# A change to a kernel

A Trainium2 kernel in Tile. Each change is traced through the code before it is run; then its result is given, and at the end why.

## The inputs

From the reference program:

~~~python
D_MODEL = 1024
BATCH = 1
SEQ = 256
DEPTH = 2
HEAD_DIM = 128
HEADS_PER_GROUP = 4
ATT_GROUPS = ((128, 1), (512, 4), (2048, 16))
N_GROUPS = len(ATT_GROUPS)
ATT_WIDTH = N_GROUPS * HEADS_PER_GROUP * HEAD_DIM
ATT_OUT = HEADS_PER_GROUP * HEAD_DIM
ROPE_DIM = HEAD_DIM // 4
ROPE_THETA = 500000.0
NEG_INF = -1e30
HYENA_WIDTH = D_MODEL
HYENA_ORDER = 2
SHORT_CONV = 3
FILTER_EMB = 33
FILTER_HIDDEN = 64
FILTER_INIT_SCALE = 0.05
DECAY_TARGET = 1e-2
FAST_DECAY_PCT = 0.3
SLOW_DECAY_PCT = 1.5
IN_WIDTH = 3 * ATT_WIDTH + 3 * HYENA_WIDTH
N_BRANCH = 2
D_FF = ((8 * D_MODEL // 3 + 255) // 256) * 256
RMS_EPS = 1e-6
kernel_name = "hybrid_dilated_attn_hyena_block"
_drawn_inputs = setup_inputs
def setup_inputs(seed: int = 0) -> dict:
    key = jax.random.key(seed)
    ks = jax.random.split(key, 24)
    def nrm(k, shape, scale):
        return jax.random.normal(k, shape, jnp.float32) * scale
    def gain(k):
        return 1.0 + nrm(k, (DEPTH, D_MODEL), 0.05)
    return {
        "x": nrm(ks[0], (BATCH, SEQ, D_MODEL), 1.0),
        "norm_mix_pre": gain(ks[1]),
        "norm_mix_post": gain(ks[2]),
        "norm_ffn_pre": gain(ks[3]),
        "norm_ffn_post": gain(ks[4]),
        "w_in": nrm(ks[5], (DEPTH, D_MODEL, IN_WIDTH), D_MODEL ** -0.5),
        "conv_w": nrm(ks[6], (DEPTH, SHORT_CONV, 3 * HYENA_WIDTH), SHORT_CONV ** -0.5),
        "conv_b": nrm(ks[7], (DEPTH, 3 * HYENA_WIDTH), 0.02),
        "filt_w1": nrm(ks[8], (DEPTH, FILTER_EMB, FILTER_HIDDEN), FILTER_EMB ** -0.5),
        "filt_b1": nrm(ks[9], (DEPTH, FILTER_HIDDEN), 0.02),
        "filt_freq1": 1.0 + nrm(ks[10], (DEPTH, FILTER_HIDDEN), 0.1),
        "filt_w2": nrm(ks[11], (DEPTH, FILTER_HIDDEN, FILTER_HIDDEN), FILTER_HIDDEN ** -0.5),
        "filt_b2": nrm(ks[12], (DEPTH, FILTER_HIDDEN), 0.02),
        "filt_freq2": 1.0 + nrm(ks[13], (DEPTH, FILTER_HIDDEN), 0.1),
        "filt_w3": nrm(ks[14], (DEPTH, FILTER_HIDDEN, 2 * HYENA_ORDER * HYENA_WIDTH),
                       FILTER_HIDDEN ** -0.5 * FILTER_INIT_SCALE),
        "hyena_bias": nrm(ks[15], (DEPTH, HYENA_ORDER, HYENA_WIDTH), 1.0),
        "w_o_attn": nrm(ks[16], (DEPTH, ATT_OUT, D_MODEL), ATT_OUT ** -0.5),
        "w_o_hyena": nrm(ks[17], (DEPTH, HYENA_WIDTH, D_MODEL), HYENA_WIDTH ** -0.5),
        "w_gate": nrm(ks[18], (DEPTH, D_MODEL, N_BRANCH * D_MODEL), D_MODEL ** -0.5),
        "b_gate": nrm(ks[19], (DEPTH, N_BRANCH * D_MODEL), 0.02),
        "w_out": nrm(ks[20], (DEPTH, D_MODEL, D_MODEL), D_MODEL ** -0.5),
        "w_gate_up": nrm(ks[21], (DEPTH, D_MODEL, 2 * D_FF), D_MODEL ** -0.5),
        "w_down": nrm(ks[22], (DEPTH, D_FF, D_MODEL), D_FF ** -0.5),
    }
def setup_inputs(seed=0):
    import zlib
    import numpy as np
    out = dict(_drawn_inputs(seed))
    spreads = {}
    factors = {'filt_b1': 6.18, 'filt_b2': 6.686, 'filt_freq2': 2.792, 'b_gate': 5.531}
    for name, (base, spread) in spreads.items():
        noise = np.random.default_rng([zlib.crc32(name.encode()), seed]).standard_normal(out[name].shape)
        drawn = base * np.exp(spread * noise) if base else spread * noise
        out[name] = __import__('jax').numpy.asarray(drawn.astype(out[name].dtype))
    for name, factor in factors.items():
        out[name] = (out[name] * factor).astype(out[name].dtype)
    return out
~~~

## The kernel

This version passes the check below.

~~~python
import math
import numpy as np
import concourse.bass as bass
from concourse import mybir
from concourse.masks import make_identity
F32 = mybir.dt.float32
F32R = mybir.dt.float32r
BF16 = mybir.dt.bfloat16
AF = mybir.ActivationFunctionType
OP = mybir.AluOpType
PSUM = bass.MemoryType.PSUM
P = 128
D = 1024
L = 256
DEPTH = 2
KT = D // P
D_FF = 2816
NF = D_FF // P
SCALE = 128 ** -0.5
EPS = 1e-6
MAGIC = 1.5 * 2.0 ** 23
POOL_LO = 5
PC_H, PC_G, PC_OH, PC_OA, PC_OUT, PC_GU, PC_DN = 0, 24, 40, 48, 52, 60, 104
N_PIECES = 126
def trunk(tc, nc, a, out):
    import contextlib
    from collections import deque
    es = contextlib.ExitStack()
    with es:
        es.enter_context(tc.manual_schedule(engines={mybir.EngineType.PE}))
        pool = lambda name, bufs=1, **kw: es.enter_context(tc.tile_pool(name=name, bufs=bufs, **kw))
        cst = pool("cst")
        wp = pool("wp")
        big = pool("big")
        sm = pool("sm")
        ps = pool("ps", space=PSUM)
        def acc():
            return ps.tile([P, 512], F32, tag="ps", bufs=8, name="acc")
        pst = psm = acc
        def bigt(dt=F32, name="big"):
            return big.tile([P, 1024], dt, tag="big", bufs=17, name=name)
        def t512(name):
            return sm.tile([P, 512], F32, tag="t512", bufs=7, name=name)
        def r512(name):
            return sm.tile([P, 512], F32R, tag="r512", bufs=8, name=name)
        def f256(name, dt=F32):
            return sm.tile([P, L], dt, tag="f256", bufs=4, name=name)
        def s1(name):
            return sm.tile([P, 1], F32, tag="s1", bufs=12, name=name)
        def mm(o, lT, r, start, stop):
            nc.tensor.matmul(o, lT, r, start=start, stop=stop)
        def mm3(o, lh, ll, rh, rl, start, stop):
            mm(o, lh, rh, start, False)
            mm(o, lh, rl, False, False)
            mm(o, ll, rh, False, stop)
        def hi_of(o, i):
            nc.scalar.activation(o, i, AF.Copy)
        def lo_of(o, i, h, eng=None):
            (eng or nc.vector).tensor_tensor(o, i, h, op=OP.subtract)
        vtt = nc.vector.tensor_tensor
        ptt = nc.gpsimd.tensor_tensor
        stt = nc.vector.scalar_tensor_tensor
        active, queue = [], deque()
        def tick(most=2):
            while queue and len(active) < most:
                active.append(queue.popleft())
            for g in list(active):
                if next(g, "end") == "end":
                    active.remove(g)
        def drain():
            while active or queue:
                tick()
        TAIL = 6
        START = 6
        def order():
            for l in range(DEPTH):
                for p in range(24):
                    yield a["wq"][l, p], 768, "big" if p in (2, 4) else "wp"
                for p in range(PC_H, PC_OH):
                    yield a["wa"][l, p], 1024, "wp"
                for p in range(24, 48):
                    yield a["wq"][l, p], 768, "wp"
                for p in range(PC_OH, N_PIECES):
                    k = p - PC_OUT
                    w = "big" if 2 <= k < 5 or (l == 1 and 16 <= p - PC_DN < 19) else "wp"
                    yield a["wa"][l, p], 1024, w
        source = order()
        ready = deque()
        count = [0]
        def prefetch():
            nxt = next(source, None)
            if nxt is None:
                return
            src, n, where = nxt
            raw = wp.tile([P, 1024], F32, tag="raw", bufs=3, name="raw")
            nc.sync.dma_start(raw[:, :n], src)
            if where == "big":
                h, lo = bigt(F32R, name="whi"), bigt(F32R, name="wlo")
            else:
                h = wp.tile([P, 1024], F32R, tag="hi", bufs=5, name="whi")
                lo = wp.tile([P, 1024], F32R, tag="lo", bufs=5, name="wlo")
            hi_of(h[:, :n], raw[:, :n])
            count[0] += 1
            lo_of(lo[:, :n], raw[:, :n], h[:, :n], nc.gpsimd if POOL_LO and count[0] % POOL_LO == 0 else None)
            ready.append((h, lo))
        def piece():
            while len(ready) < 3:
                n = len(ready)
                prefetch()
                if len(ready) == n:
                    break
            return ready.popleft()
        X = [cst.tile([P, D], F32, name=f"X{i}") for i in range(2)]
        for i in range(2):
            nc.sync.dma_start(X[i], a["x"][i * P:(i + 1) * P, :])
        ident = cst.tile([P, P], F32, name="ident")
        make_identity(nc, ident)
        mh = cst.tile([P, 1], F32, name="mh")
        nc.vector.memset(mh, -0.5)
        rope = cst.tile([P, 2, 2, 48], F32, name="rope")
        mask = cst.tile([P, 2, 512], BF16, name="mask")
        cw = cst.tile([P, DEPTH, 24, 4], F32, name="cw")
        bgt = cst.tile([P, DEPTH, 16], F32, name="bgt")
        fpar = cst.tile([P, DEPTH, 4], F32, name="fpar")
        fc = bigt(name="fc")
        zT = fc[0:33, 0:256]
        fw1 = fc[0:33, 256:384].rearrange("p (l a) -> p l a", l=DEPTH)
        fw2 = fc[0:64, 384:640].rearrange("p (l a) -> p l a", l=DEPTH)
        dft_h = cst.tile([P, 4, P], F32R, name="dft_h")
        dft_l = cst.tile([P, 4, P], F32R, name="dft_l")
        inv = cst.tile([P, 4, P], F32, name="inv")
        gst = [cst.tile([P, 2, P], F32R, name=f"gst{l}") for l in range(DEPTH)]
        def load_filter_consts():
            nc.sync.dma_start(zT, a["zT"])
            nc.sync.dma_start(fw1, a["fw1"])
            nc.sync.dma_start(fw2, a["fw2"])
            nc.sync.dma_start(fpar, a["fpar"])
            nc.sync.dma_start(bgt, a["bg"])
        def load_consts():
            nc.sync.dma_start(cw, a["cw"])
            nc.sync.dma_start(inv, a["dft"][:, 512:1024].rearrange("p (a b) -> p a b", a=4))
            t = t512("dftraw")
            nc.sync.dma_start(t, a["dft"][:, 0:512])
            hv, lv = (x[:, :, :].rearrange("p a b -> p (a b)") for x in (dft_h, dft_l))
            hi_of(hv, t)
            lo_of(lv, t, hv)
            nc.sync.dma_start(rope, a["rope"])
            t = bigt(name="mask32")
            nc.sync.dma_start(t, a["mask"].rearrange("p a b -> p (a b)"))
            nc.gpsimd.tensor_copy(mask[:, :, :].rearrange("p a b -> p (a b)"), t)
        def sine(o, pre, n, par, c0):
            arg = f256("arg")[:n]
            nc.vector.tensor_scalar(arg, pre, par[:n, c0:c0 + 1], par[:n, c0 + 1:c0 + 2], op0=OP.add, op1=OP.mult)
            k = f256("kk")[:n]
            nc.vector.tensor_scalar(k, arg, 1.0 / (2 * math.pi), MAGIC, op0=OP.mult, op1=OP.add)
            nc.vector.tensor_scalar(k, k, MAGIC, None, op0=OP.subtract)
            c1 = 6.28125
            c2 = math.floor((2 * math.pi - c1) * 2 ** 21) / 2 ** 21
            c3 = 2 * math.pi - c1 - c2
            for c in (c1, c2, c3):
                stt(arg, k, -c, arg, op0=OP.mult, op1=OP.add)
            nc.vector.tensor_scalar(arg, arg, math.pi, -math.pi, op0=OP.min, op1=OP.max)
            nc.scalar.activation(o, arg, AF.Sin)
        def filter_mlp(l):
            p1 = psm()
            mm(p1[:64, :L], fw1[:, l, :], zT, True, True)
            h1 = f256("h1")[:64]
            sine(h1, p1[:64, :L], 64, fpar[:, l, :], 0)
            yield
            yield
            yield
            p2 = psm()
            mm(p2[:, :L], fw2[:, l, :], h1, True, True)
            g = f256("g")
            sine(g, p2[:, :L], P, fpar[:, l, :], 2)
            gh = f256("gh", F32R)
            hi_of(gh, g)
            gv = gst[l][:, :, :].rearrange("p a b -> p (a b)")
            hi_of(gv[0:64], g[0:64])
            lo_of(gv[64:128], g[64:128], gh[64:128])
            yield
            yield
        def new_filter(l):
            K = [[[bigt(name=f"K{v}{j}{h}") for h in range(2)] for j in range(2)] for v in range(2)]
            fd = bigt(F32R, name="fd")
            def consts():
                t = t512("dftraw")
                nc.sync.dma_start(t, a["dft"][:, 1024:1536])
                hi_of(fd[:, 0:512], t)
                lo_of(fd[:, 512:1024], t, fd[:, 0:512])
                return
                yield
            return K, [consts()] + [filter_chunk(l, v, cc, K, fd) for cc in range(4) for v in range(2)]
        def filter_chunk(l, v, cc, K, fd):
            w = t512("w3")
            nc.sync.dma_start(w, a["w3"][l, v, cc])
            dec = sm.tile([P, 2, 256], F32, tag="dec", bufs=1, name="dec")
            nc.sync.dma_start(dec, a["dec"][cc])
            bb = sm.tile([P, 256], F32, tag="bb", bufs=1, name="bb")
            nc.sync.dma_start(bb, a["hyb"][l, v, cc * 256:(cc + 1) * 256].partition_broadcast(P))
            sd = t512("sd")
            ptt(sd[:, 0:256], w[:, 0:256], w[:, 256:512], op=OP.add)
            ptt(sd[:, 256:512], w[:, 0:256], w[:, 256:512], op=OP.subtract)
            sh, sl = r512("sh"), r512("sl")
            hi_of(sh, sd)
            lo_of(sl[:64], sd[:64], sh[:64], nc.gpsimd)
            yield
            yield
            Dh, Dl = [], []
            for e in range(2):
                h = psm()
                mm(h, gst[l][:, e, :], sh, True, False)
                mm(h, gst[l][0:64, e, :], sl[0:64], False, True)
                d = t512("dd")
                for q in range(2):
                    vtt(d[:, q * 256:(q + 1) * 256], h[:, q * 256:(q + 1) * 256], dec[:, e, :], op=OP.mult)
                dh, dl = r512("dh"), r512("dl")
                hi_of(dh, d)
                lo_of(dl, d, dh)
                Dh.append(dh)
                Dl.append(dl)
            yield
            yield
            hh, cq = cc // 2, cc % 2
            for s in range(2):
                z = psm()
                for e in range(2):
                    b = (2 * s + e) * P
                    mm3(z[:, e * 256:(e + 1) * 256], fd[:, b:b + P], fd[:, 512 + b:512 + b + P],
                        Dh[e][:, s * 256:(s + 1) * 256], Dl[e][:, s * 256:(s + 1) * 256], True, True)
                ev = f256("ev")
                if s == 0:
                    vtt(ev, z[:, 0:256], bb, op=OP.add)
                else:
                    nc.scalar.activation(ev, z[:, 0:256], AF.Copy)
                k0 = K[v][0][hh][:, cq * 512 + s * 256: cq * 512 + s * 256 + 256]
                k1 = K[v][1][hh][:, cq * 512 + s * 256: cq * 512 + s * 256 + 256]
                vtt(k0, z[:, 256:512], ev, op=OP.add)
                if s == 0:
                    vtt(k1, ev, z[:, 256:512], op=OP.subtract)
                else:
                    vtt(k1, z[:, 256:512], ev, op=OP.subtract)
            yield
        def gain(l, n):
            g = bigt(name="gain")
            nc.sync.dma_start(g, a["gains"][l, n].partition_broadcast(P))
            return g
        def rstd_of(halves):
            ss = sm.tile([P, 2], F32, tag="s2", bufs=4, name="ss")
            for h in range(2):
                jk = sm.tile([P, 512], BF16, tag="junk", bufs=1, name="jk")
                nc.scalar.activation(jk, halves[h], AF.Square, scale=D ** -0.5, accum_out=ss[:, h:h + 1])
            v, r = s1("nv"), s1("nr")
            nc.gpsimd.tensor_scalar(v, ss[:, 0:1], ss[:, 1:2], EPS, op0=OP.add, op1=OP.add)
            ptt(r, v, mh, op=OP.pow)
            return r
        HALF = [slice(0, 512), slice(512, 1024)]
        def post_norm(i, g, banks):
            with tc.high_priority():
                t = [t512("pn") for h in range(2)]
                r = rstd_of(banks)
                for h in range(2):
                    vtt(t[h], banks[h], g[:, HALF[h]], op=OP.mult)
                for h in range(2):
                    stt(X[i][:, HALF[h]], t[h], r, X[i][:, HALF[h]], op0=OP.mult, op1=OP.add)
        def pre_norm(i, g):
            with tc.high_priority():
                r = rstd_of([X[i][:, s] for s in HALF])
                u = bigt(name="u")
                for s in HALF:
                    stt(u[:, s], X[i][:, s], r, g[:, s], op0=OP.mult, op1=OP.mult)
            return u
        def to_cols(i, u, U):
            UH, UL = U
            with tc.high_priority():
                for h in range(2):
                    t = pst()
                    for q in range(4):
                        nc.tensor.transpose(t[:, q * P:(q + 1) * P], u[:, h * 512 + q * P: h * 512 + (q + 1) * P],
                                            ident)
                    uh = UH[:, i, 4 * h:4 * h + 4, :].rearrange("p a b -> p (a b)")
                    ul = UL[:, i, 4 * h:4 * h + 4, :].rearrange("p a b -> p (a b)")
                    hi_of(uh, t)
                    lo_of(ul, t, uh)
        def new_U():
            return (cst.tile([P, 2, KT, P], F32R, tag="UH", name="UH"),
                    cst.tile([P, 2, KT, P], F32R, tag="UL", name="UL"))
        def col_proj(U):
            UH, UL = U
            wh, wl = piece()
            o = acc()[:, :L]
            for k in range(KT):
                s = slice(k * P, (k + 1) * P)
                mm3(o, wh[:, s], wl[:, s], UH[:, :, k, :], UL[:, :, k, :], k == 0, k == KT - 1)
            return o
        def rows_of(U, o, i, pc, kk, n):
            UH, UL = U
            for k in range(2):
                kt = 2 * kk + k
                w = slice(k * n, (k + 1) * n)
                mm3(o[:, :n], UH[:, i, kt, :], UL[:, i, kt, :], pc[0][:, w], pc[1][:, w], kt == 0, kt == KT - 1)
        def row_proj(l, n, left, mid, late=()):
            banks = [[acc() for h in range(2)] for i in range(2)]
            def part(k, i, pc, lr, hs=(0, 1)):
                for h in hs:
                    mm3(banks[i][h], lr[0][:, i * P:(i + 1) * P], lr[1][:, i * P:(i + 1) * P],
                        pc[0][:, HALF[h]], pc[1][:, HALF[h]], k == 0, k == n - 1)
            held = []
            nt = mid[0]
            for k in range(n):
                pc, lr = piece(), left(k)
                part(k, 0, pc, lr)
                if k < n - nt:
                    part(k, 1, pc, lr)
                    tick()
                else:
                    held.append((k, pc, lr))
            g, g2 = gain(l, mid[1]), gain(*mid[2]) if mid[2] else None
            post_norm(0, g, banks[0])
            us = [pre_norm(0, g2)] if g2 else None
            queue.extend(late)
            for h in range(2):
                for k, pc, lr in held:
                    part(k, 1, pc, lr, (h,))
                    if late:
                        tick()
            post_norm(1, g, banks[1])
            if g2:
                us.append(pre_norm(1, g2))
            return us
        def ct(T, c, n=1):
            return T[c // 4][:, (c % 4) * L:(c % 4 + n) * L]
        def fold(z):
            f = z.rearrange("p c (r a) -> p c r a", r=4)[:, :, :, 0:32]
            b = z[:, :, ::-1].rearrange("p c (r a) -> p c r a", r=4)[:, :, :, 0:32]
            return f, b
        def conv(v, cc, z, xg, K):
            f, b = fold(z)
            eo = sm.tile([P, 2, 2, P], F32, tag="t512", bufs=7, name="eo")
            ptt(eo[:, 0].rearrange("p c (r a) -> p c r a", r=4), f, b, op=OP.add)
            ptt(eo[:, 1].rearrange("p c (r a) -> p c r a", r=4), f, b, op=OP.subtract)
            yield
            yield
            t = pst()
            for q in range(4):
                nc.tensor.transpose(t[:, q * P:(q + 1) * P], eo[:, q // 2, q % 2, :], ident)
            nh, nl = r512("nh"), r512("nl")
            hi_of(nh, t)
            lo_of(nl, t, nh)
            yield
            Y = []
            for j in range(2):
                zz = psm()
                for s in range(2):
                    mm3(zz[:, s * 256:(s + 1) * 256], dft_h[:, 2 * s + j, :], dft_l[:, 2 * s + j, :],
                        nh[:, s * 256:(s + 1) * 256], nl[:, s * 256:(s + 1) * 256], True, True)
                Kt = K[v][j][cc // 2][:, (cc % 2) * 512:(cc % 2) * 512 + 512]
                t1, t2 = t512("t1"), t512("t2")
                vtt(t1, zz, Kt, op=OP.mult)
                vtt(t2[:, 0:256], zz[:, 0:256], Kt[:, 256:512], op=OP.mult)
                vtt(t2[:, 256:512], zz[:, 256:512], Kt[:, 0:256], op=OP.mult)
                ptt(t1[:, 0:256], t1[:, 0:256], t1[:, 256:512], op=OP.subtract)
                ptt(t1[:, 256:512], t2[:, 0:256], t2[:, 256:512], op=OP.add)
                Y.append(t1)
            yield
            yield
            pq = psm()
            for c in range(2):
                for s in range(2):
                    w = slice(s * 256 + c * P, s * 256 + (c + 1) * P)
                    for j in range(2):
                        mm(pq[:, w], Y[j][:, w], inv[:, 2 * s + j, :], j == 0, j == 1)
            pe = f256("pe")
            nc.scalar.activation(pe, pq[:, 0:256], AF.Copy)
            ys = t512("ys")
            vtt(ys[:, 0:256], pq[:, 256:512], pe, op=OP.add)
            vtt(ys[:, 256:512], pe, pq[:, 256:512], op=OP.subtract)
            f, b = fold(xg)
            for q, w in enumerate((f, b)):
                ptt(w, w, ys[:, q * 256:(q + 1) * 256].rearrange("p (c r a) -> p c r a", c=2, r=4), op=OP.mult)
            yield
            yield
        def shortconv(l, y, u, c):
            w = [cw[:, l, c, q:q + 1] for q in range(4)]
            nc.scalar.activation(y, u, AF.Identity, bias=w[3], scale=w[1])
            stt(y[:, 64:256], u[:, 0:192], w[0], y[:, 64:256], op0=OP.mult, op1=OP.add)
            stt(y[:, 0:192], u[:, 64:256], w[2], y[:, 0:192], op0=OP.mult, op1=OP.add)
            stt(y[:, 1:64], u[:, 192:255], w[0], y[:, 1:64], op0=OP.mult, op1=OP.add)
            stt(y[:, 192:255], u[:, 1:64], w[2], y[:, 192:255], op0=OP.mult, op1=OP.add)
        def rotary(xq, i):
            xq = xq.rearrange("p (h d) -> p h d", d=P)
            x1, x2 = xq[:, :, 0:16], xq[:, :, 16:32]
            cs, sn = (rope[:, i, q, :].rearrange("p (h d) -> p h d", d=16) for q in range(2))
            rt = sm.tile([P, 4, 48], F32, tag="rt", bufs=2, name="rt")
            v4 = [rt[:, q, :].rearrange("p (h d) -> p h d", d=16) for q in range(4)]
            ptt(v4[0], x1, cs, op=OP.mult)
            ptt(v4[1], x2, sn, op=OP.mult)
            ptt(v4[2], x2, cs, op=OP.mult)
            ptt(v4[3], x1, sn, op=OP.mult)
            ptt(x1, v4[0], v4[1], op=OP.subtract)
            ptt(x2, v4[2], v4[3], op=OP.add)
        def attend(s, qk, vt, OT):
            GG = [bigt(name="G") for _ in range(2)]
            G = [GG[0][:, 0:512], GG[0][:, 512:1024], GG[1][:, 0:512]]
            for g in range(3):
                t = pst()
                for q in range(4):
                    j, i = q // 2, q % 2
                    nc.tensor.transpose(t[:, q * P:(q + 1) * P], qk[i][:, j * 384 + g * P: j * 384 + (g + 1) * P],
                                        ident)
                if g < 2:
                    nc.scalar.activation(G[g], t, AF.Copy)
                else:
                    nc.vector.tensor_copy(G[g], t)
                if g:
                    yield
            S = bigt(name="S")
            for i in range(2):
                sp = psm()
                mm(sp[:, 0:256], G[0][:, i * P:(i + 1) * P], G[0][:, 256:512], True, True)
                for g in (1, 2):
                    mm(sp[:, P + g * P:2 * P + g * P], G[g][:, i * P:(i + 1) * P],
                       G[g][:, 256 + i * P:256 + (i + 1) * P], True, True)
                Si = S[:, HALF[i]]
                mx, nm, den, rd = s1("mx"), s1("nm"), s1("den"), s1("rd")
                nc.vector.tensor_tensor_reduce(out=Si, in0=sp, in1=mask[:, i, :], scale=1.0, scalar=-3.0e38,
                                               op0=OP.add, op1=OP.max, accum_out=mx)
                nc.gpsimd.tensor_scalar(nm, mx, -SCALE, None, op0=OP.mult)
                nc.scalar.activation(Si, Si, AF.Exp, bias=nm, scale=SCALE, accum_out=den)
                nc.vector.reciprocal(rd, den)
                nc.vector.tensor_scalar(Si, Si, rd, None, op0=OP.mult)
            yield
            yield
            yield
            PT = bigt(name="PT")
            for i in range(2):
                t = pst()
                for q in range(4):
                    nc.tensor.transpose(t[:, q * P:(q + 1) * P], S[:, i * 512 + q * P:i * 512 + (q + 1) * P], ident)
                if i:
                    nc.scalar.activation(PT[:, HALF[i]], t, AF.Copy)
                else:
                    nc.vector.tensor_copy(PT[:, HALF[i]], t)
            yield
            op = psm()
            for i in range(2):
                for b in range(4):
                    kt = b if b < 2 else i
                    g = 0 if b < 2 else b - 1
                    w = slice(kt * 384 + g * P, kt * 384 + (g + 1) * P)
                    mm(op[:, i * P:(i + 1) * P], vt[:, w], PT[:, i * 512 + b * P:i * 512 + (b + 1) * P], b == 0, b == 3)
            w = slice(s * L, (s + 1) * L)
            hi_of(OT[0][:, w], op[:, :L])
            lo_of(OT[1][:, w], op[:, :L], OT[0][:, w])
            yield
        def qkv_out(j, i, o, qk, vt):
            if j < 2:
                w = slice(j * 384, (j + 1) * 384)
                nc.scalar.activation(qk[i][:, w], o[:, :384], AF.Copy)
                rotary(qk[i][:, w], i)
            else:
                nc.scalar.activation(vt[:, i * 384:(i + 1) * 384], o[:, :384], AF.Copy)
        def mixer(l, us, K):
            U = new_U()
            qk = [bigt(name="qk") for i in range(2)]
            o = [[acc() for i in range(2)] for j in range(2)]
            pcs = []
            to_cols(0, us[0], U)
            for n in range(START):
                pcs.append(piece())
                if n == START - 2:
                    to_cols(1, us[1], U)
                rows_of(U, o[n // 4][0], 0, pcs[n], n % 4, 384)
                tick()
            for n in range(START):
                rows_of(U, o[n // 4][1], 1, pcs[n], n % 4, 384)
                tick()
            for n in range(START, 8):
                pc = piece()
                for i in range(2):
                    rows_of(U, o[n // 4][i], i, pc, n % 4, 384)
                tick()
            for j in range(2):
                for i in range(2):
                    qkv_out(j, i, o[j][i], qk, None)
            OT = bigt(F32R, name="OTH"), bigt(F32R, name="OTL")
            def slot(s, qk, then=None):
                vt = bigt(name="vt")
                for j in range(3) if s else (2,):
                    if j == 2 and then:
                        drain()
                        then()
                    o = [acc() for i in range(2)]
                    for kk in range(4):
                        pc = piece()
                        for i in range(2):
                            rows_of(U, o[i], i, pc, kk, 384)
                        if kk < 3:
                            tick()
                    for i in range(2):
                        qkv_out(j, i, o[i], qk, vt)
                    tick()
                return attend(s, qk, vt, OT)
            queue.append(slot(0, qk))
            queue.append(slot(1, [bigt(name="qk") for i in range(2)]))
            X1 = [bigt(name="X1") for h in range(2)]
            X2 = [bigt(name="X2") for h in range(2)]
            for cc in range(4):
                hv = t512("hv")
                for T, c0 in ((None, 0), (X1, 8), (X2, 16)):
                    for q in range(2):
                        c = 2 * cc + q
                        shortconv(l, ct(T, c) if T else hv[:, q * L:(q + 1) * L], col_proj(U), c0 + c)
                        tick()
                x1c, x2c = (ct(T, 2 * cc, 2).rearrange("p (c n) -> p c n", c=2) for T in (X1, X2))
                hvc = hv[:, :].rearrange("p (c n) -> p c n", c=2)
                def both(cc=cc, hvc=hvc, x1c=x1c, x2c=x2c):
                    yield from conv(0, cc, hvc, x1c, K)
                    yield from conv(1, cc, x1c, x2c, K)
                queue.append(both())
            GT = [bigt(name="GT") for h in range(4)]
            for c in range(16):
                nc.scalar.activation(ct(GT, c), col_proj(U), AF.Sigmoid, bias=bgt[:, l, c:c + 1])
                tick()
            ZH, ZL = [], []
            def z_split():
                for h in range(2):
                    zh, zl = bigt(F32R, name="zh"), bigt(F32R, name="zl")
                    hi_of(zh, X2[h])
                    lo_of(zl, X2[h], zh)
                    ZH.append(zh)
                    ZL.append(zl)
            for s in (2, 3):
                att = slot(s, [bigt(name="qk") for i in range(2)], z_split if s == 3 else None)
                if s == 2:
                    drain()
                queue.append(att)
            for c in range(8):
                wh, wl = piece()
                o = acc()
                for k in range(KT):
                    s = slice(k * P, (k + 1) * P)
                    mm3(o[:, :L], wh[:, s], wl[:, s], ct(ZH, k), ct(ZL, k), k == 0, k == KT - 1)
                vtt(ct(GT, 8 + c), ct(GT, 8 + c), o[:, :L], op=OP.mult)
                tick()
            drain()
            MH = [bigt(F32R, name="MH") for h in range(2)]
            ML = [bigt(F32R, name="ML") for h in range(2)]
            for c in range(8):
                if c % 2 == 0:
                    wh, wl = piece()
                o = acc()
                for k in range(4):
                    s = slice((c % 2) * 512 + k * P, (c % 2) * 512 + (k + 1) * P)
                    mm3(o[:, :L], wh[:, s], wl[:, s], ct([OT[0]], k), ct([OT[1]], k), k == 0, k == 3)
                g0 = ct(GT, c)
                vtt(g0, g0, o[:, :L], op=OP.mult)
                vtt(g0, g0, ct(GT, 8 + c), op=OP.add)
                hi_of(ct(MH, c), g0)
                lo_of(ct(ML, c), g0, ct(MH, c))
            return row_proj(l, KT, lambda k: (ct(MH, k), ct(ML, k)), (TAIL, 1, (l, 2)))
        def ffn(l, us, late):
            U = new_U()
            HF = [bigt(name="HF") for f in range(6)]
            o = [acc() for i in range(2)]
            pcs = []
            hn = t512("hn")
            for i in range(2):
                to_cols(i, us[i], U)
                for n in range(4):
                    if i == 0:
                        pcs.append(piece())
                    rows_of(U, o[i], i, pcs[n], n, 512)
                sl = f256("silu")
                nc.scalar.activation(sl, o[i][:, 0:256], AF.Silu)
                vtt(hn[:, i * 256:(i + 1) * 256], o[i][:, 256:512], sl, op=OP.mult)
            def first():
                yield
                t = pst()
                for q in range(4):
                    f, i = q // 2, q % 2
                    nc.tensor.transpose(t[:, q * P:(q + 1) * P], hn[:, i * 256 + f * P:i * 256 + (f + 1) * P], ident)
                nc.scalar.activation(HF[0][:, 0:512], t, AF.Copy)
                yield
            queue.appendleft(first())
            for f in range(2, NF):
                oa, ob = col_proj(U), col_proj(U)
                sl = f256("silu")
                nc.scalar.activation(sl, oa, AF.Silu)
                vtt(ct(HF, f), ob, sl, op=OP.mult)
                tick()
            def left(f):
                hs = r512("hs") if l + 1 == DEPTH and f % 2 else sm.tile([P, 512], F32R, tag="hs", bufs=5, name="hs")
                hi_of(hs[:, :L], ct(HF, f))
                lo_of(hs[:, L:], ct(HF, f), hs[:, :L])
                return hs[:, :L], hs[:, L:]
            return row_proj(l, NF, left, (3, 3, (l + 1, 0)) if l + 1 < DEPTH else (TAIL, 3, None),
                            late)
        g = gain(0, 0)
        us = [pre_norm(i, g) for i in range(2)]
        for _ in range(3):
            prefetch()
        load_filter_consts()
        queue.extend(filter_mlp(l) for l in range(DEPTH))
        K, jobs = new_filter(0)
        queue.extend(jobs)
        load_consts()
        for l in range(DEPTH):
            us = mixer(l, us, K)
            if l + 1 < DEPTH:
                K, jobs = new_filter(l + 1)
                queue.extend(jobs[:-2])
                jobs = jobs[-2:]
            us = ffn(l, us, jobs)
            jobs = []
        for i in range(2):
            nc.sync.dma_start(out[i * P:(i + 1) * P, :], X[i])
PERM = 4 * (np.arange(L) % 64) + np.arange(L) // 64
def _tables():
    c = {}
    inv = (np.float32(500000.0) ** (-np.arange(0, 32, 2, dtype=np.float32) / np.float32(32))).astype(np.float32)
    ang = PERM.astype(np.float32)[:, None] * inv[None, :]
    rope = np.stack([np.cos(ang), np.sin(ang)], 1).astype(np.float32)
    rope = np.tile(rope, (1, 1, 3)).reshape(2, P, 2, 48).transpose(1, 0, 2, 3)
    c["rope"] = np.ascontiguousarray(rope)
    mask = np.full((P, 2, 512), -1e30, np.float32)
    for i in range(2):
        tq = PERM[i * P:(i + 1) * P][:, None]
        ok0 = np.abs(tq - PERM[None, :]) <= 64
        tk = PERM[i * P:(i + 1) * P][None, :]
        ok1 = (tq % 4 == tk % 4) & (np.abs(tq - tk) <= 256)
        ok2 = (tq % 16 == tk % 16) & (np.abs(tq - tk) <= 1024)
        mask[:, i, :][np.concatenate([ok0, ok1, ok2], 1)] = 0.0
    c["mask"] = mask
    m = np.arange(P)
    n = 4 * (m % 32) + m // 32
    freq = 2 * np.pi * (np.arange(256) + 0.5) / 512
    fr = [freq[:P], freq[255 - m]]
    blocks = []
    for fn in (np.cos, np.sin):
        for j in range(2):
            blocks.append(fn((n[:, None] - 127.5) * fr[j][None, :]))
    for fn in (np.cos, np.sin):
        for j in range(2):
            blocks.append(fn(fr[j][:, None] * (n[None, :] - 127.5)) / 256)
    for fn in (np.cos, np.sin):
        for e in range(2):
            blocks.append(fn((2 * m[:, None] + e) * freq[None, :P]))
    c["dft"] = np.concatenate(blocks, 1).astype(np.float32)
    t = np.linspace(0.0, 1.0, L, dtype=np.float32)[:, None]
    w = (2.0 * np.pi * np.arange(L, dtype=np.float32)[:, None] / L).astype(np.float32)
    f = np.linspace(1e-4, 15, 16, dtype=np.float32)[None, :]
    z = np.concatenate([t, np.cos(f * w), -np.sin(f * w)], -1).astype(np.float32)
    eo = np.concatenate([np.arange(0, L, 2), np.arange(1, L, 2)])
    c["zT"] = np.ascontiguousarray(z[eo].T)
    deltas = np.linspace(math.log(1e-2) / 1.5, math.log(1e-2) / 0.3, D, dtype=np.float32)
    dec = np.exp(-t * np.abs(deltas)[None, :]).astype(np.float32)[eo]
    c["dec"] = np.ascontiguousarray(dec.reshape(2, P, 4, 256).transpose(2, 1, 0, 3))
    return c
def _col_pieces(w):
    k, n = w.shape
    return w.reshape(k // P, P, n // P, P).transpose(2, 1, 0, 3).reshape(n // P, P, k)
def _pack(i):
    d = _tables()
    d["x"] = np.ascontiguousarray(i["x"][0][PERM])
    d["gains"] = np.stack([i["norm_mix_pre"], i["norm_mix_post"], i["norm_ffn_pre"], i["norm_ffn_post"]], 1)
    wa = np.empty((DEPTH, N_PIECES, P, 1024), np.float32)
    wq = np.empty((DEPTH, 48, P, 768), np.float32)
    for l in range(DEPTH):
        win = i["w_in"][l]
        hv, x1, x2 = (_col_pieces(win[:, 4608 + q * D:4608 + (q + 1) * D]) for q in range(3))
        for cc in range(4):
            c = slice(2 * cc, 2 * cc + 2)
            wa[l, PC_H + 6 * cc:PC_H + 6 * cc + 6] = np.concatenate([hv[c], x1[c], x2[c]])
        wa[l, PC_G:PC_G + 16] = _col_pieces(i["w_gate"][l])
        wa[l, PC_OH:PC_OH + 8] = _col_pieces(i["w_o_hyena"][l])
        wa[l, PC_OA:PC_OA + 4] = _col_pieces(i["w_o_attn"][l]).reshape(4, 2, P, 512).transpose(0, 2, 1, 3).reshape(
            4, P, 1024)
        wa[l, PC_OUT:PC_OUT + 8] = i["w_out"][l].reshape(8, P, D)
        gu = i["w_gate_up"][l].reshape(D, 2, D_FF)
        wa[l, PC_GU:PC_GU + 4] = gu[:, :, :256].reshape(4, 2, P, 512).transpose(0, 2, 1, 3).reshape(4, P, 1024)
        for q in range(2):
            wa[l, PC_GU + 4 + q:PC_GU + 44:2] = _col_pieces(gu[:, q, 256:])
        wa[l, PC_DN:PC_DN + NF] = i["w_down"][l].reshape(NF, P, D)
        q = win[:, :4608].reshape(4, 2, P, 3, 3, 4, P)
        wq[l] = q.transpose(5, 3, 0, 2, 1, 4, 6).reshape(48, P, 768)
    d["wa"], d["wq"] = wa, wq
    cwb = np.concatenate([i["conv_w"], i["conv_b"][:, None, :]], 1)
    d["cw"] = np.ascontiguousarray(cwb.reshape(DEPTH, 4, 24, P).transpose(3, 0, 2, 1))
    d["bg"] = np.ascontiguousarray(i["b_gate"].reshape(DEPTH, 16, P).transpose(2, 0, 1))
    fp = np.stack([i["filt_b1"], i["filt_freq1"], i["filt_b2"], i["filt_freq2"]], -1)
    d["fpar"] = np.ascontiguousarray(np.concatenate([fp, fp], 1).transpose(1, 0, 2))
    d["fw1"] = np.ascontiguousarray(i["filt_w1"].transpose(1, 0, 2))
    w2 = i["filt_w2"]
    d["fw2"] = np.ascontiguousarray(np.concatenate([w2, w2], 2).transpose(1, 0, 2))
    w3 = i["filt_w3"].reshape(DEPTH, 64, 2, 2, 4, 256).transpose(0, 2, 4, 1, 3, 5)
    w3 = w3.reshape(DEPTH, 2, 4, 64, 512)
    d["w3"] = np.ascontiguousarray(np.concatenate([w3, w3], 3))
    d["hyb"] = i["hyena_bias"]
    return d
_OUT_SHAPE = (L, D)
def kernel(**inputs):
    import concourse.bacc as _bacc
    import concourse.tile as _tile
    from concourse.bass_utils import run_bass_kernel_spmd as _run
    arrays = {k: np.ascontiguousarray(v) for k, v in _pack({k: np.asarray(v) for k, v in inputs.items()}).items()}
    nc = _bacc.Bacc("TRN2", target_bir_lowering=False, num_devices=1)
    feeds, aps = {}, {}
    for name, v in arrays.items():
        feeds[f"in_{name}_dram"] = v
        aps[name] = nc.dram_tensor(f"in_{name}_dram", v.shape, mybir.dt.from_np(v.dtype), kind="ExternalInput").ap()
    out = nc.dram_tensor("out_0_dram", _OUT_SHAPE, F32, kind="ExternalOutput").ap()
    with _tile.TileContext(nc, schedule_with_timeline_sim=True) as tc:
        trunk(tc, nc, aps, out)
    r = _run(nc, [feeds], core_ids=[0])
    y = r.results[0]["out_0_dram"]
    res = np.empty((1, L, D), np.float32)
    res[0, PERM] = y
    return res
~~~

## The check

Each version is built for the chip and then run in the instruction-level simulator with its race detector on. The run must end, and the outputs must be finite and agree with the reference within bounds. A version can fail by a data race, a semaphore race, a deadlock, NaN or inf, wrong values, a read of memory that it has not written, or a refusal by the build. The simulator fills memory that was never written with NaN and refuses most reads of bytes that still belong to an earlier tile. Tile gives a tile its slot at its first write; tiles of one tag take their slots in the order in which the code first writes them, while other ready work may be reordered; a deadlock over slots is found when the kernel is built.

## Change 1, to the kernel above

~~~diff
--- before.py
+++ after.py
@@ -20,6 +20,7 @@
 EPS = 1e-6
 MAGIC = 1.5 * 2.0 ** 23
 POOL_LO = 5
+URGENT = 2500
 PC_H, PC_G, PC_OH, PC_OA, PC_OUT, PC_GU, PC_DN = 0, 24, 40, 48, 52, 60, 104
 N_PIECES = 126
 def trunk(tc, nc, a, out):
@@ -38,7 +39,7 @@
             return ps.tile([P, 512], F32, tag="ps", bufs=8, name="acc")
         pst = psm = acc
         def bigt(dt=F32, name="big"):
-            return big.tile([P, 1024], dt, tag="big", bufs=17, name=name)
+            return big.tile([P, 1024], dt, tag="big", bufs=21, name=name)
         def t512(name):
             return sm.tile([P, 512], F32, tag="t512", bufs=7, name=name)
         def r512(name):
@@ -111,8 +112,7 @@
                     break
             return ready.popleft()
         X = [cst.tile([P, D], F32, name=f"X{i}") for i in range(2)]
-        for i in range(2):
-            nc.sync.dma_start(X[i], a["x"][i * P:(i + 1) * P, :])
+        nc.sync.dma_start(X[0], a["x"][0:P, :])
         ident = cst.tile([P, P], F32, name="ident")
         make_identity(nc, ident)
         mh = cst.tile([P, 1], F32, name="mh")
@@ -181,7 +181,7 @@
             yield
             yield
         def new_filter(l):
-            K = [[[bigt(name=f"K{v}{j}{h}") for h in range(2)] for j in range(2)] for v in range(2)]
+            K = [[[None, None], [None, None]] for v in range(2)]
             fd = bigt(F32R, name="fd")
             def consts():
                 t = t512("dftraw")
@@ -190,14 +190,21 @@
                 lo_of(fd[:, 512:1024], t, fd[:, 0:512])
                 return
                 yield
-            return K, [consts()] + [filter_chunk(l, v, cc, K, fd) for cc in range(4) for v in range(2)]
-        def filter_chunk(l, v, cc, K, fd):
+            sh = {}
+            return K, [consts()] + [filter_chunk(l, v, cc, K, fd, sh) for cc in range(4) for v in range(2)]
+        def filter_chunk(l, v, cc, K, fd, shared):
             w = t512("w3")
             nc.sync.dma_start(w, a["w3"][l, v, cc])
-            dec = sm.tile([P, 2, 256], F32, tag="dec", bufs=1, name="dec")
-            nc.sync.dma_start(dec, a["dec"][cc])
+            if v == 0:
+                dec = sm.tile([P, 2, 256], F32, tag="dec", bufs=2, name="dec")
+                nc.sync.dma_start(dec, a["dec"][cc])
+                shared[cc] = dec
+            dec = shared[cc]
             bb = sm.tile([P, 256], F32, tag="bb", bufs=1, name="bb")
             nc.sync.dma_start(bb, a["hyb"][l, v, cc * 256:(cc + 1) * 256].partition_broadcast(P))
+            if cc % 2 == 0:
+                for j in range(2):
+                    K[v][j][cc // 2] = bigt(name=f"K{v}{j}{cc // 2}")
             sd = t512("sd")
             ptt(sd[:, 0:256], w[:, 0:256], w[:, 256:512], op=OP.add)
             ptt(sd[:, 256:512], w[:, 0:256], w[:, 256:512], op=OP.subtract)
@@ -248,15 +255,17 @@
         def rstd_of(halves):
             ss = sm.tile([P, 2], F32, tag="s2", bufs=4, name="ss")
             for h in range(2):
-                jk = sm.tile([P, 512], BF16, tag="junk", bufs=1, name="jk")
+                jk = sm.tile([P, 512], BF16, tag="f256", bufs=4, name="jk")
                 nc.scalar.activation(jk, halves[h], AF.Square, scale=D ** -0.5, accum_out=ss[:, h:h + 1])
             v, r = s1("nv"), s1("nr")
             nc.gpsimd.tensor_scalar(v, ss[:, 0:1], ss[:, 1:2], EPS, op0=OP.add, op1=OP.add)
             ptt(r, v, mh, op=OP.pow)
             return r
+        def urgent():
+            return tc.high_priority(URGENT)
         HALF = [slice(0, 512), slice(512, 1024)]
         def post_norm(i, g, banks):
-            with tc.high_priority():
+            with urgent():
                 t = [t512("pn") for h in range(2)]
                 r = rstd_of(banks)
                 for h in range(2):
@@ -264,70 +273,66 @@
                 for h in range(2):
                     stt(X[i][:, HALF[h]], t[h], r, X[i][:, HALF[h]], op0=OP.mult, op1=OP.add)
         def pre_norm(i, g):
-            with tc.high_priority():
+            with urgent():
                 r = rstd_of([X[i][:, s] for s in HALF])
                 u = bigt(name="u")
                 for s in HALF:
                     stt(u[:, s], X[i][:, s], r, g[:, s], op0=OP.mult, op1=OP.mult)
             return u
         def to_cols(i, u, U):
-            UH, UL = U
-            with tc.high_priority():
+            with urgent():
                 for h in range(2):
                     t = pst()
                     for q in range(4):
                         nc.tensor.transpose(t[:, q * P:(q + 1) * P], u[:, h * 512 + q * P: h * 512 + (q + 1) * P],
                                             ident)
-                    uh = UH[:, i, 4 * h:4 * h + 4, :].rearrange("p a b -> p (a b)")
-                    ul = UL[:, i, 4 * h:4 * h + 4, :].rearrange("p a b -> p (a b)")
+                    uh, ul = (x[:, i * 512:(i + 1) * 512] for x in U[h])
                     hi_of(uh, t)
                     lo_of(ul, t, uh)
         def new_U():
-            return (cst.tile([P, 2, KT, P], F32R, tag="UH", name="UH"),
-                    cst.tile([P, 2, KT, P], F32R, tag="UL", name="UL"))
+            return [(bigt(F32R, name="UH"), bigt(F32R, name="UL")) for h in range(2)]
+        def u_cols(U, k, i=None):
+            vs = [x[:, :].rearrange("p (i k n) -> p i k n", i=2, k=4) for x in U[k // 4]]
+            return [v[:, :, k % 4, :] if i is None else v[:, i, k % 4, :] for v in vs]
         def col_proj(U):
-            UH, UL = U
             wh, wl = piece()
             o = acc()[:, :L]
             for k in range(KT):
                 s = slice(k * P, (k + 1) * P)
-                mm3(o, wh[:, s], wl[:, s], UH[:, :, k, :], UL[:, :, k, :], k == 0, k == KT - 1)
+                mm3(o, wh[:, s], wl[:, s], *u_cols(U, k), k == 0, k == KT - 1)
             return o
         def rows_of(U, o, i, pc, kk, n):
-            UH, UL = U
             for k in range(2):
                 kt = 2 * kk + k
                 w = slice(k * n, (k + 1) * n)
-                mm3(o[:, :n], UH[:, i, kt, :], UL[:, i, kt, :], pc[0][:, w], pc[1][:, w], kt == 0, kt == KT - 1)
-        def row_proj(l, n, left, mid, late=()):
+                mm3(o[:, :n], *u_cols(U, kt, i), pc[0][:, w], pc[1][:, w], kt == 0, kt == KT - 1)
+        def row_proj(l, n, left, tail, gn, nxt):
             banks = [[acc() for h in range(2)] for i in range(2)]
             def part(k, i, pc, lr, hs=(0, 1)):
                 for h in hs:
                     mm3(banks[i][h], lr[0][:, i * P:(i + 1) * P], lr[1][:, i * P:(i + 1) * P],
                         pc[0][:, HALF[h]], pc[1][:, HALF[h]], k == 0, k == n - 1)
             held = []
-            nt = mid[0]
             for k in range(n):
                 pc, lr = piece(), left(k)
                 part(k, 0, pc, lr)
-                if k < n - nt:
+                if k < n - tail:
                     part(k, 1, pc, lr)
                     tick()
                 else:
                     held.append((k, pc, lr))
-            g, g2 = gain(l, mid[1]), gain(*mid[2]) if mid[2] else None
+            g, g2 = gain(l, gn), gain(*nxt) if nxt else None
             post_norm(0, g, banks[0])
-            us = [pre_norm(0, g2)] if g2 else None
-            queue.extend(late)
+            u0 = pre_norm(0, g2) if nxt else None
+            U = None
             for h in range(2):
                 for k, pc, lr in held:
+                    if nxt and h and k == n - 2:
+                        U = new_U()
+                        to_cols(0, u0, U)
                     part(k, 1, pc, lr, (h,))
-                    if late:
-                        tick()
             post_norm(1, g, banks[1])
-            if g2:
-                us.append(pre_norm(1, g2))
-            return us
+            return U, pre_norm(1, g2) if nxt else None
         def ct(T, c, n=1):
             return T[c // 4][:, (c % 4) * L:(c % 4 + n) * L]
         def fold(z):
@@ -460,26 +465,21 @@
                 rotary(qk[i][:, w], i)
             else:
                 nc.scalar.activation(vt[:, i * 384:(i + 1) * 384], o[:, :384], AF.Copy)
-        def mixer(l, us, K):
-            U = new_U()
+        def mixer(l, U, u1, K):
             qk = [bigt(name="qk") for i in range(2)]
             o = [[acc() for i in range(2)] for j in range(2)]
             pcs = []
-            to_cols(0, us[0], U)
             for n in range(START):
                 pcs.append(piece())
                 if n == START - 2:
-                    to_cols(1, us[1], U)
+                    to_cols(1, u1, U)
                 rows_of(U, o[n // 4][0], 0, pcs[n], n % 4, 384)
-                tick()
             for n in range(START):
                 rows_of(U, o[n // 4][1], 1, pcs[n], n % 4, 384)
-                tick()
             for n in range(START, 8):
                 pc = piece()
                 for i in range(2):
                     rows_of(U, o[n // 4][i], i, pc, n % 4, 384)
-                tick()
             for j in range(2):
                 for i in range(2):
                     qkv_out(j, i, o[j][i], qk, None)
@@ -558,18 +558,18 @@
                 vtt(g0, g0, ct(GT, 8 + c), op=OP.add)
                 hi_of(ct(MH, c), g0)
                 lo_of(ct(ML, c), g0, ct(MH, c))
-            return row_proj(l, KT, lambda k: (ct(MH, k), ct(ML, k)), (TAIL, 1, (l, 2)))
-        def ffn(l, us, late):
-            U = new_U()
+            return row_proj(l, KT, lambda k: (ct(MH, k), ct(ML, k)), TAIL, 1, (l, 2))
+        def ffn(l, U, u1):
             HF = [bigt(name="HF") for f in range(6)]
             o = [acc() for i in range(2)]
             pcs = []
             hn = t512("hn")
             for i in range(2):
-                to_cols(i, us[i], U)
                 for n in range(4):
                     if i == 0:
                         pcs.append(piece())
+                        if n == 3:
+                            to_cols(1, u1, U)
                     rows_of(U, o[i], i, pcs[n], n, 512)
                 sl = f256("silu")
                 nc.scalar.activation(sl, o[i][:, 0:256], AF.Silu)
@@ -590,28 +590,30 @@
                 vtt(ct(HF, f), ob, sl, op=OP.mult)
                 tick()
             def left(f):
-                hs = r512("hs") if l + 1 == DEPTH and f % 2 else sm.tile([P, 512], F32R, tag="hs", bufs=5, name="hs")
+                hs = r512("hs") if f % 2 else sm.tile([P, 512], F32R, tag="hs", bufs=5, name="hs")
                 hi_of(hs[:, :L], ct(HF, f))
                 lo_of(hs[:, L:], ct(HF, f), hs[:, :L])
                 return hs[:, :L], hs[:, L:]
-            return row_proj(l, NF, left, (3, 3, (l + 1, 0)) if l + 1 < DEPTH else (TAIL, 3, None),
-                            late)
+            return row_proj(l, NF, left, TAIL, 3, (l + 1, 0) if l + 1 < DEPTH else None)
         g = gain(0, 0)
+        nc.sync.dma_start(X[1], a["x"][P:2 * P, :])
         us = [pre_norm(i, g) for i in range(2)]
         for _ in range(3):
             prefetch()
         load_filter_consts()
+        K, jobs = new_filter(0)
         queue.extend(filter_mlp(l) for l in range(DEPTH))
-        K, jobs = new_filter(0)
         queue.extend(jobs)
         load_consts()
+        U, u1 = new_U(), us[1]
+        to_cols(0, us[0], U)
         for l in range(DEPTH):
-            us = mixer(l, us, K)
+            U, u1 = mixer(l, U, u1, K)
             if l + 1 < DEPTH:
                 K, jobs = new_filter(l + 1)
-                queue.extend(jobs[:-2])
-                jobs = jobs[-2:]
-            us = ffn(l, us, jobs)
+                queue.extend(jobs[:5])
+            U, u1 = ffn(l, U, u1)
+            queue.extend(jobs[5:])
             jobs = []
         for i in range(2):
             nc.sync.dma_start(out[i * P:(i + 1) * P, :], X[i])
~~~

### Trace

1. The hunks in order.
- `URGENT = 2500`: a priority constant only.
- `bigt`: tag "big" goes from 17 to 21 slots of 4 KiB.
- X: the X[1] load moves after `gain(0, 0)`.
- `new_filter`/`filter_chunk`: K tiles are made inside the chunk; `dec` gets bufs=2 and is shared by v=0 and v=1.
- `rstd_of`: `jk` moves to tag f256 (512 BF16 = 1024 bytes).
- norms and `to_cols`: they use `urgent()`; U becomes four "big" tiles.
- `row_proj`: new signature; the next U and the first `to_cols` go inside the tail; ticks there are gone.
- `mixer`: U and u1 are passed in, and 14 ticks are removed.
- `ffn`: `TAIL` is passed for both layers; `hs` takes r512 for odd f in both layers.
- driver: new queue split (5 jobs, then 4), and an initial `new_U`/`to_cols`.

2. Space, in bytes per partition, with small tiles padded to 32.
- wp: raw 12288 + hi 20480 + lo 20480 = 53248.
- big: 21*4096 = 86016.
- sm: t512 14336 + r512 16384 + f256 4096 + dec 4096 + bb 1024 + hs 10240 + rt 1536 + s1 384 + s2 128 = 52224.
- cst: X 8192, ident 512, mh 32, rope 768, mask 2048, cw 768, bgt 128, fpar 32, dft_h, dft_l and inv 6144, gst 2048 = 20672.

The total is 212160. The Trainium skill's SBUF page leaves about 208 KiB. It fits by about 700 bytes, provided the padding is as assumed.

3. X[1] and `dec`. Is X[1] read before its load? `nc.sync.dma_start(X[1], ...)` stands before `us = [pre_norm(i, g) ...]`, so no. Is `shared[cc]` set before v=1 reads it? The queue keeps the filter jobs in FIFO order, and the jobs list puts v=0 before v=1 for each cc. A third `dec` needs cc=0 finished; at most two chunks are active, so cc=0 has ended when cc=2 starts. Both close.

4. Is K still None when a conv reads it? `Kt = K[v][j][cc // 2]` is evaluated inside the generator. Layer 0 ticks: the filter MLPs take 1-6, chunk cc0 v0 takes 7-12, the last chunk 26-31, attend(0) starts at 31, and `both` for cc=0 starts at 39. In layer 1, `jobs[5:]` is queued before that mixer's attends. Every K exists by then.

5. Does the "big" tag still fit with 14 fewer ticks? Slot 0 gives ticks 1-4, slot 1 gives 5-16, the hv loop 17-40. At tick 24 live: U 4, qk 4, vt 2, fd 1, K 8, X1[0], X2[0] = 21. fd is last read at tick 30, then X1[1] takes its place. At tick 31 attend(0) first writes GG[0], a 22nd tile.

That looks like a stall, but qk is released by the PE transposes into PSUM, which do not need GG. The g=2 transposes at tick 32 free two slots, which GG[0] and GG[1] take. For attend(1) the same occurs one tick later, with about six of eight PSUM slots held. The scores matmuls then free the GG slots for the next tiles of the tag. It is tight but passes: at tick 38 live are U 4, K 8, X 4, OT 2 = 18, and K halves go free (ticks 43, 50) before GT needs its fourth tile.

6. `row_proj` from the mixer of layer 0, n=8, tail=6. Held pieces are k=2..7. `order()` marks `2 <= k < 5` as "big", so three go to "big" and three to hi/lo. Two more prefetched pieces make five of `bufs=5`. The "big" count: MH/ML 4, pieces 6, gains 2, u0 1, U 4, u1 1 = 18 of 21. `to_cols` takes PSUM beyond the four banks, and eight exist. This closes.

7. `row_proj` from `ffn` of layer 0: `return row_proj(l, NF, left, TAIL, 3, ...)`, n=22. Before, this call had a tail of 3 for l=0; now it has `TAIL = 6`.
- First trip k=0: `part(k, 0, ...)` and `part(k, 1, ...)`; the piece is done.
- Middle trip k=15: 15 < 16, the same.
- k=16: 16 < 16 is false, so `held.append((k, pc, lr))`. The same for 17 to 21: six pieces held.

Where do those pieces live? `w = "big" if 2 <= k < 5 or (l == 1 and 16 <= p - PC_DN < 19) else "wp"`. With l=0 and p - PC_DN = 16..21, k = p - PC_OUT is 68..73, so all six are "wp". The relief for 16..18 is only for l == 1, and no hunk touches `order()`.

8. Each held piece has one tile of tag "hi" and one of "lo", `bufs=5` each. Pieces 16 to 20 take all five. Piece 21 needs a sixth hi tile, first written by `hi_of(h[:, :n], raw[:, :n])`.

Can an earlier one be released without it? Tile 16's last access is `part(k, 1, pc, lr, (h,))`, which stands after the k loop. PE is under `tc.manual_schedule(engines={mybir.EngineType.PE})`, so its instructions keep code order, and `part(21, 0, ...)` comes before any held `part(k, 1, ...)`. That matmul reads piece 21. So piece 21 waits for the slot of piece 16, whose release waits for a PE instruction behind the one that waits for piece 21. Priority (`urgent`) cannot break this, since PE order is fixed. The cycle does not depend on timing.

9. Does the left operand add to it? Held hs tiles are three of tag hs (5) and three of r512 (8), so that part closes. In layer 1 the pieces 16 to 18 are in "big", leaving three held in hi, so only layer 0 locks.

10. Remaining places. `jk` is written by ACT into an f256 slot, legal and of equal size. `u_cols` views have KT/2 = 4 blocks per tile, matching the `i * 512` writes. No value error is seen.

11. Weighing: the space is close but adds up. The "big" pressure at tick 31 resolves through PE. The layer 0 FFN tail holds six pieces in five hi/lo slots, with the release behind the wait in PE order; it holds on every schedule and would be found when the kernel is built. The forecast is a deadlock over slots.

Verdict before the run: it deadlocks (chance of passing: 4 in 100).

### Result

The version deadlocked.

~~~text
DeadlockException: Deadlock detected!
Tile bb_6904 (needed by I-6905, InstDMACopy from kernel.py::204) is waiting for a slot of tag 'bb' (without tag= or offset=, a tile's tag is its name) of pool 'sm' (bufs=1); all of that tag's slots are held by bb_6891.
Tile whi_6513 (needed by I-6515, InstActivation from kernel.py::58) is waiting for a slot of tag 'hi' of pool 'wp' (bufs=5); all of that tag's slots are held by whi_6426, whi_6447, whi_6468, whi_6483, whi_6498.
Tile raw_6674 (needed by I-6675, InstDMACopy from kernel.py::97) is waiting for a slot of tag 'raw' (without tag= or offset=, a tile's tag is its name) of pool 'wp' (bufs=3); all of that tag's slots are held by raw_6511, raw_6526, raw_6541.
If the tiles on a line above must be live at the same time, raise bufs= for their tag or give some of them another tag.
  line 715, in kernel: with _tile.TileContext(nc, schedule_with_timeline_sim=True) as tc:
~~~

## Trying a fix

Steps 7 and 8 found it: `whi_6513` is down piece 21 of layer 0, and `whi_6426` to `whi_6498` are pieces 16 to 20 filling `bufs=5`. The `raw` and `bb` lines wait behind it. `order()` must send 16 to 18 to "big" in both layers.

~~~diff
--- before.py
+++ after.py
@@ -84,5 +84,5 @@
                 for p in range(PC_OH, N_PIECES):
                     k = p - PC_OUT
-                    w = "big" if 2 <= k < 5 or (l == 1 and 16 <= p - PC_DN < 19) else "wp"
+                    w = "big" if 2 <= k < 5 or 16 <= p - PC_DN < 19 else "wp"
                     yield a["wa"][l, p], 1024, w
         source = order()
~~~

Three held pieces plus two prefetched ones fill exactly five hi/lo pairs, and none needs a sixth before the held matmuls. In "big" the tail counts fd 1, K 4, pieces 6, gains 2, u0 1, U 4 and u1 1: 19 of 21 once HF is spent. No bytes are added. The risk is a later shortage in layer 1's mixer, where K, U, qk and attention tiles come close to 21; its counts appear to close. Chance of passing: 85 in 100.

The patched version passed the check.

The pass confirms that moving pieces 16 to 18 of layer 0 removes the deadlock, and that the `raw` and `bb` lines needed no cure of their own: `bufs=3` and `bufs=1` stayed. The feared shortage in layer 1's mixer did not come, though the pass proves no single count such as 19 of 21. The patch cures the fault for the check, adds no order, and keeps the tail of six; it spends three more "big" pairs. The patched version was not run on a chip.

## Why change 1 failed

The rule that decides: a tile's slot comes free only after its last access, and with the PE in `manual_schedule` a matmul that stands later in the code cannot release a slot for one that stands earlier. It comes from the code and the message. Before the change layer 0 held three down pieces, within the five pairs, so the relief was needed only in layer 1, which held six.

On a chip. The build stops while the instructions are being ordered, so no program exists and nothing reaches a chip.

The trace in hindsight. Steps 7 and 8 hold and decided it. The pass of the patched version also settles the doubts of steps 2 and 5: the total fits, so the padding that step 2 assumed did no harm, and 21 "big" slots suffice, even with three more pairs taken there. No second fault appeared.

To carry over. When a change lengthens the run of weight pieces held for a second pass, count for each layer, per tag, the tiles that must be live together before the first of them can be released, and compare that with `bufs`. Check also that the placement rule that relieves the tag covers that layer. With PE in code order one held tile too many is a cycle; a prefetched tile whose readers stand behind the releasing matmuls can wait for its slot without one.
